# A change to a kernel

A Trainium2 kernel in raw Bass. Each change is traced through the code before it is run; then its result is given, and at the end why.

## The inputs

From the reference program:

~~~python
D_MODEL = 1024
BATCH = 1
SEQ = 256
DEPTH = 2
CHUNK = 64
Q_BLOCK = 128
HEAD_DIM = 64
A_HEADS = 8
A_KV_HEADS = 2
A_WINDOW = 128
A_WINDOW_CHUNKS = A_WINDOW // CHUNK
B_HEADS = 8
FORGET_BIAS_INIT = 2.0
C_HEADS = D_MODEL // (2 * HEAD_DIM)
A_Q = A_HEADS * HEAD_DIM
A_KV = A_KV_HEADS * HEAD_DIM
B_W = B_HEADS * HEAD_DIM
EVEN_IN = A_Q + 2 * A_KV + 3 * B_W + B_HEADS
EVEN_MIX = A_Q + B_W
C_QK = 2 * C_HEADS * HEAD_DIM
C_V = C_HEADS * 2 * HEAD_DIM
ODD_IN = 2 * C_QK + C_V
D_FF = 2816
N_EXPERTS = 8
TOP_K = 2
D_FF_EXPERT = 3584
MOE_BLOCK = 256
N_EVEN = (DEPTH + 1) // 2
N_ODD = DEPTH // 2
ALPHA = (2.0 * DEPTH) ** 0.25
BETA = (8.0 * DEPTH) ** -0.25
LN_EPS = 1e-5
RMS_EPS = 1e-5
NEG_INF = -1e30
kernel_name = "hybrid_swa_fox_diffattn_moe_deepnorm"
_drawn_inputs = setup_inputs
def setup_inputs(seed: int = 0) -> dict:
    key = jax.random.key(seed)
    ks = iter(jax.random.split(key, 32))
    def nrm(shape, scale):
        return scale * jax.random.normal(next(ks), shape, jnp.float32)
    D = D_MODEL
    return {
        "x": nrm((BATCH, SEQ, D), 1.0),
        "e_w_in": nrm((N_EVEN, D, EVEN_IN), D ** -0.5),
        "e_b_forget": FORGET_BIAS_INIT + nrm((N_EVEN, B_HEADS), 0.1),
        "e_sinks": nrm((N_EVEN, A_HEADS), 0.5),
        "e_w_out": nrm((N_EVEN, EVEN_MIX, D), BETA * EVEN_MIX ** -0.5),
        "e_ln1_g": 1.0 + nrm((N_EVEN, D), 0.02),
        "e_ln1_b": nrm((N_EVEN, D), 0.02),
        "e_w_gate": nrm((N_EVEN, D, D_FF), D ** -0.5),
        "e_w_up": nrm((N_EVEN, D, D_FF), D ** -0.5),
        "e_w_down": nrm((N_EVEN, D_FF, D), BETA * D_FF ** -0.5),
        "e_ln2_g": 1.0 + nrm((N_EVEN, D), 0.02),
        "e_ln2_b": nrm((N_EVEN, D), 0.02),
        "o_w_in": nrm((N_ODD, D, ODD_IN), D ** -0.5),
        "o_lambda_q1": nrm((N_ODD, HEAD_DIM), 0.1),
        "o_lambda_k1": nrm((N_ODD, HEAD_DIM), 0.1),
        "o_lambda_q2": nrm((N_ODD, HEAD_DIM), 0.1),
        "o_lambda_k2": nrm((N_ODD, HEAD_DIM), 0.1),
        "o_subln_g": 1.0 + nrm((N_ODD, 2 * HEAD_DIM), 0.02),
        "o_w_out": nrm((N_ODD, C_V, D), BETA * C_V ** -0.5),
        "o_ln1_g": 1.0 + nrm((N_ODD, D), 0.02),
        "o_ln1_b": nrm((N_ODD, D), 0.02),
        "o_w_router": nrm((N_ODD, D, N_EXPERTS), D ** -0.5),
        "o_w_gate": nrm((N_ODD, N_EXPERTS, D, D_FF_EXPERT), D ** -0.5),
        "o_w_up": nrm((N_ODD, N_EXPERTS, D, D_FF_EXPERT), D ** -0.5),
        "o_w_down": nrm((N_ODD, N_EXPERTS, D_FF_EXPERT, D), BETA * D_FF_EXPERT ** -0.5),
        "o_ln2_g": 1.0 + nrm((N_ODD, D), 0.02),
        "o_ln2_b": nrm((N_ODD, D), 0.02),
    }
def setup_inputs(seed=0):
    import zlib
    import numpy as np
    out = dict(_drawn_inputs(seed))
    spreads = {}
    factors = {'e_b_forget': 64.0,
     'e_sinks': 8.0,
     'o_lambda_q1': 3.264,
     'o_lambda_k1': 5.007,
     'o_lambda_q2': 3.233,
     'o_lambda_k2': 4.407,
     'o_subln_g': 7.521,
     'o_ln2_g': 7.793,
     'o_ln2_b': 7.844}
    for name, (base, spread) in spreads.items():
        noise = np.random.default_rng([zlib.crc32(name.encode()), seed]).standard_normal(out[name].shape)
        drawn = base * np.exp(spread * noise) if base else spread * noise
        out[name] = __import__('jax').numpy.asarray(drawn.astype(out[name].dtype))
    for name, factor in factors.items():
        out[name] = (out[name] * factor).astype(out[name].dtype)
    return out
~~~

## The kernel

This version passes the check below. Parts that the changes do not touch are left out, as marked.

~~~python
from contextlib import ExitStack
import numpy as np
import concourse.bass as bass
from concourse import mybir
ALU = mybir.AluOpType
ACT = mybir.ActivationFunctionType
AX_X = mybir.AxisListType.X
F32 = mybir.dt.float32
F32R = mybir.dt.float32r
I32 = mybir.dt.int32
P = 128
D = 1024
TOK = 256
TB = TOK // P
KT = D // P
CHUNK = 64
DH = 64
HEADS = 8
A_Q, A_KV, B_W = 512, 128, 512
D_FF = 2816
N_EXP = 8
D_FFE = 3584
ALPHA = 4.0 ** 0.25
EPS = 1e-5
LAMBDA_INIT = 0.8 - 0.6 * float(np.exp(-0.3))
BIG = 3.0e38
UNIT = 2048
FC = D_FF // 256
EC = D_FFE // 512
U_IN_E, U_OUT, U_FFN, U_IN_O = 10, 4, 3 * FC, 12
K_OUT_E = U_IN_E
K_FFN = K_OUT_E + U_OUT
K_IN_O = K_FFN + U_FFN
K_OUT_O = K_IN_O + U_IN_O
N_DENSE = K_OUT_O + U_OUT
PER_EXP = 6 * EC
SPLIT_AHEAD = 3
N_MOE = N_EXP * PER_EXP
N_PASS1 = N_MOE + SPLIT_AHEAD
DENSE_SLOTS = 7
SLOTS = 14
assert N_DENSE % DENSE_SLOTS == 0 and PER_EXP % SLOTS == 0
assert N_DENSE % SPLIT_AHEAD == 0 and PER_EXP % SPLIT_AHEAD == 0
FFN_ORDER = []
for _c in range(FC):
    FFN_ORDER += [("gate", _c), ("up", _c)] + ([("down", _c - 1)] if _c else [])
FFN_ORDER.append(("down", FC - 1))
# ... lines 48 to 63 stand in the diff
GROUPS = [("A", 0, 0), ("A", 1, 0), ("B", 0, 0), ("B", 1, 0),
          ("C", 0, 0), ("C", 1, 0), ("C", 0, 1), ("C", 1, 1)]
TR_BEFORE = [0]
for _kind, _qblk, _map in GROUPS:
    TR_BEFORE.append(TR_BEFORE[-1] + (2 * (_qblk + 1) if _kind != "C" or _map == 1 else 0))
WARM_START, WARM_FIRST, WARM_NORM = 9, 6, 12
WARM_ROUTE = 2
WARM_TURN = 4
def hidden_after(what, c):
    if what == "up" and c in (0, FC - 1):
        return c
    if what == "down" and c + 1 < FC - 1:
        return c + 1
    return None
def slope(h):
    return 2.0 ** (-(h + 1))
def dense_slot(k):
    if k < N_DENSE:
        return k % DENSE_SLOTS, k // DENSE_SLOTS + 1
    return moe_slot(k - N_DENSE)
def moe_slot(m):
    s = (m + DENSE_SLOTS) % SLOTS
# ... lines 86 to 92 stand in the diff
    with ExitStack() as ctx:
        def sb(name, shape, dt=F32):
            return ctx.enter_context(nc.sbuf_tensor(name, shape, dt))
        def sem(name):
            return ctx.enter_context(nc.semaphore(name))
        raw = sb("raw", [P, SLOTS * UNIT])
        whi = sb("whi", [P, SPLIT_AHEAD, UNIT], F32R)
        wlo = sb("wlo", [P, SPLIT_AHEAD, UNIT], F32R)
        x = sb("x", [P, TB, D])
        acc = sb("acc", [P, TB, D])
        xt = sb("xt", [P, KT, 2, TOK], F32R)
        xth, xtl = xt[:, :, 0, :], xt[:, :, 1, :]
        hth = sb("hth", [P, 512], F32R)
        htl = sb("htl", [P, 512], F32R)
        htmp = sb("htmp", [P, 512])
        work = sb("work", [P, 1280])
        con = sb("con", [P, C_END])
        wr = sb("wr", [P, KT, N_EXP])
        ohot_t = sb("ohot_t", [P, TOK], F32R)
        mx = sb("mx", [P, 2, 8])
        negm = sb("negm", [P, 2, 8])
        sm = sb("sm", [P, 4, 8])
        den = sb("den", [P, 2, 8])
        rec = sb("rec", [P, 2, 8])
        snk = sb("snk", [P, 3, 8])
        logf = sb("logf", [P, TB, 8])
        cumtok = sb("cumtok", [P, TB, 8])
        biasb = sb("biasb", [P, 8, BIAS_W])
        stats = sb("stats", [P, TB, 6])
        var = sb("var", [P, 2, 8])
        std = sb("std", [P, 2, 8])
        eps = sb("eps", [P, 1])
        lam = sb("lam", [P, 4])
        sub_g = sb("sub_g", [P, 1])
        posm = sb("posm", [P, TB, 17])
        gates = sb("gates", [P, TB, 17])
        flag = sb("flag", [1, 1], I32)
        slot_tok = sb("slot_tok", [P, 1], I32)
        cum_rows = nc.dram_tensor("cum_rows", (8, TOK), F32, kind="Internal").ap()
        pick_row = mx[:, 0, 0:2 * TB].bitcast(I32)
        pick_gate = rec[:, 0, 0:2 * TB]
        y_rows = nc.dram_tensor("y_rows", (N_EXP * P, D), F32, kind="Internal").ap()
        x_slots = nc.dram_tensor("x_slots", (N_EXP * P, D), F32, kind="Internal").ap()
        x_to = sb("x_to", [P, 2 * TB], I32)
        x_rows = nc.dram_tensor("x_rows", (TOK, D), F32, kind="Internal").ap()
        extra = raw[:, DENSE_SLOTS * UNIT:]
        qa = extra[:, 0:1024].rearrange("p (b t) -> p b t", t=TOK)
        ka = extra[:, 1024:1536].rearrange("p (b t) -> p b t", t=TOK)
        qb = extra[:, 1536:2560].rearrange("p (b t) -> p b t", t=TOK)
        kb = extra[:, 2560:3584].rearrange("p (b t) -> p b t", t=TOK)
        ve = extra[:, 3584:4864].rearrange("p (t n) -> p t n", t=TB)
        fz = extra[:, 5376:5520].rearrange("p (i n) -> p i n", n=16)
        qo = extra[:, 0:2048].rearrange("p (b t) -> p b t", t=TOK)
        ko = extra[:, 2048:4096].rearrange("p (b t) -> p b t", t=TOK)
        vo = extra[:, 4096:6144].rearrange("p (t n) -> p t n", t=TB)
        S = [extra[:, 6144 + 2048 * i:8192 + 2048 * i].rearrange("p (h n) -> p h n", h=8) for i in range(2)]
        spare = biasb[:, :, :].rearrange("p h n -> p (h n)")
        xg = spare[:, 2048:3072]
        PT2 = [extra[:, 10240 + 2048 * i:12288 + 2048 * i].rearrange("p (k n) -> p k n", k=2) for i in range(2)]
        PT = 2 * PT2 + [None, None, PT2[0], PT2[1]]
        PROB = 2 * S + [S[0], extra[:, 12288:14336].rearrange("p (h n) -> p h n", h=8), S[1], S[1]]
        def hidden(c):
            if c < FC - 1:
                return [t[:, :].rearrange("p (k n) -> p k n", k=2) for t in (hth, htl)]
            return xth[:, 0:2, :], xtl[:, 0:2, :]
        cum_t = biasb[0:8, 0, 0:TOK]
        cum_all = extra[:, 12288:14336].rearrange("p (h t) -> p h t", h=8)
        gb_extra = extra[:, 12288:14336].rearrange("p (i n) -> p i n", i=2)
        gb_last = raw[:, LAST_SLOT * UNIT:(LAST_SLOT + 1) * UNIT].rearrange("p (i n) -> p i n", i=2)
        y = work[:, 0:1024]
        gate_sum = htmp[:, :].rearrange("p (k n) -> p k n", k=2)
        up_sum = work[:, 256:768].rearrange("p (k n) -> p k n", k=2)
        picked = [spare[:, D * i:D * i + D] for i in range(3)] + [y]
        xo = raw[:, (LAST_SLOT + 1) * UNIT:(LAST_SLOT + 2) * UNIT].rearrange("p (t n) -> p t n", t=TB)
        bias = work[:, 0:B_END]
        xt_plain = [spare[:, 2048 - D * tb:3072 - D * tb].rearrange("p (k n) -> p k n", k=KT) for tb in range(TB)]
        lam_in = extra[:, 5520:5712].rearrange("p (i n) -> p i n", n=DH)
        lam_in2 = biasb[:, 0, 0:DH]
        ohot = work[:, 1024:1280].rearrange("p (t s) -> p t s", t=TB)
# ... lines 172 to 185 stand in the diff
        def hidden_move(engine, c, groups, done):
            for q in groups:
                for u in range(4):
                    engine.dma_start(h_moved[c % 2][32 * q:32 * q + 32, P * u:P * u + P],
                                     h_rows[c % 2][32 * u:32 * u + 32, P * q:P * q + P]).then_inc(done[c % 2], 16)
        h_turned = [acc[:, 0, 0:512], acc[:, 0, 512:1024]]
        def part_bank(q):
            return ps[(2, 3, 6, 5)[q]]
        def out_bank(nn):
            return ps[5 + nn][:, :].rearrange("p (k n) -> p k n", k=4)
        rt = [spare[:, 16 * i:16 * i + 16].rearrange("p (t n) -> p t n", t=TB) for i in range(16)]
        r1 = [spare[:, 256 + 2 * i:258 + 2 * i] for i in range(9)]
        ident = con[:, C_ID:C_ID + 128]
        tri = con[:, C_TRI:C_TRI + 128]
        ones = con[:, C_TRI + 128:C_TRI + 256]
        iota = con[:, C_IOTA:C_IOTA + 128]
        revidx = con[:, C_REV:C_REV + 8]
        ps = [ctx.enter_context(nc.psum_tensor(f"ps{i}", [P, 512], F32)) for i in range(8)]
        loaded = [sem(f"loaded{i}") for i in range(SLOTS)]
        first_in = sem("first_half_unit_in")
        q0_hi = sem("first_quarter_unit_hi_ready")
        q0_lo = sem("first_quarter_unit_lo_ready")
        q1_hi = sem("second_quarter_unit_hi_ready")
        q1_lo = sem("second_quarter_unit_lo_ready")
        q2_lo = sem("third_quarter_unit_lo_ready")
        second_in = sem("second_unit_first_half_in")
        second_hi = sem("second_unit_first_half_hi_ready")
        table_in = sem("other_consts_in")
        c_in = sem("consts_in")
        x_here = [sem(f"x_block{tb}_in") for tb in range(TB)]
        small_in = sem("small_rows_in")
        tables_in = sem("bias_and_router_in")
        gb_in = sem("gain_bias_in")
        hi_rdy = sem("hi_ready")
        lo_rdy = sem("lo_ready")
        w_used = sem("w_used")
        src_rdy = sem("src_ready")
        x_half = sem("x_first_half_ready")
        y_left = sem("branch_sum_left_halves_ready")
        xt_ps = sem("xt_in_psum")
        xth_rdy = sem("xth_ready")
        xtl_rdy = sem("xtl_ready")
        in_ev = sem("proj_evacuated")
        val_ps = sem("value_rows_of_first_block_in_psum")
        s_ps = sem("scores_in_psum")
        s_max = sem("scores_biased")
        neg_rdy = sem("negmax_ready")
        e_rdy = sem("exp_ready")
        snk_exp = sem("sink_exp_ready")
        tr_ps = sem("probs_t_in_psum")
        pt_ev = sem("probs_t_ready")
        o_ps = sem("attn_out_in_psum")
        o_ev = sem("attn_out_ready")
        fg_v = sem("forget_vector")
        fg_s = sem("forget_scalar")
        cum_ps = sem("cum_in_psum")
        cum_rdy = sem("cum_t_ready")
        cum_out = sem("cum_rows_written")
        cum_in = sem("cum_of_all_heads_in")
        bb_rdy = sem("b_bias_ready")
        lam_v = sem("lambda_sums")
        lam_s = sem("lambda_exps")
        zeroed = sem("zeroed")
        combined = sem("maps_combined")
        added = sem("norm_input_ready")
        mean_rdy = sem("mean_ready")
        sq_rdy = sem("head_squares_ready")
        var_rdy = sem("head_variances_ready")
        std_rdy = sem("std_ready")
        o_left = sem("first_block_left_heads_in_psum")
        fac_rdy = sem("head_factors_ready")
        head_left = sem("left_heads_ready")
        sum_rdy = sem("branch_sum_ready")
        f_part = sem("ffn_low_part_copied")
        f_gate = sem("ffn_gate_sum_ready")
        f_up = sem("ffn_up_sum_ready")
        f_silu = sem("ffn_silu")
        f_h = sem("ffn_hidden")
        f_hi = sem("ffn_hidden_hi")
        f_lo = sem("ffn_hidden_lo")
# ... lines 266 to 279 left out
        m_tr = sem("expert_hidden_t_in_psum")
        m_hi = sem("expert_hidden_hi")
        m_lo = sem("expert_hidden_lo")
        h_in = [sem(f"expert_hidden_first_half_moved_{i}") for i in range(2)]
        h_in2 = [sem(f"expert_hidden_second_half_moved_{i}") for i in range(2)]
# ... lines 285 to 347 left out
        def _(sp):
# ... lines 349 to 373 left out
            with sp.Fori(0, N_EXP - 1) as e:
                for j in range(PER_EXP):
# ... lines 376 to 378 left out
                    if j in MOVE_AT:
                        sp.wait_ge(m_h, e * EC + (MOVE_AT[j] + 1))
                        hidden_move(sp, MOVE_AT[j], (0, 1), h_in)
                    sp.wait_ge(lo_rdy, e * PER_EXP + (N_DENSE + j + 1))
                    load(w_moe[e * PER_EXP + (SLOTS + j)], moe_slot(SLOTS + j)[0])
            for m in range(SLOTS + (N_EXP - 1) * PER_EXP, N_MOE):
                if m == SLOTS + (N_EXP - 1) * PER_EXP + 4:
# ... lines 386 to 397 left out
            with sp.If(more > 0):
# ... lines 399 to 401 left out
                with sp.Fori(N_EXP, 2 * N_EXP - 1) as e:
                    for j in range(PER_EXP):
                        sp.wait_ge(lo_rdy, e * PER_EXP + (N_DENSE + j + 1))
                        load(w_moe[(e - N_EXP) * PER_EXP + (SLOTS + j)], moe_slot(SLOTS + j)[0])
                for m in range(SLOTS + (N_EXP - 1) * PER_EXP, N_PASS1):
# ... lines 407 to 413 left out
        def _(pool):
# ... lines 415 to 459 left out
            for n in range(1, N_EXP):
# ... lines 461 to 465 left out
                for c in range(MOVED):
                    pool.wait_ge(m_h, (n - 1) * EC + c + 1)
                    hidden_move(pool, c, (2, 3), h_in2)
# ... lines 469 to 488 left out
        def _(pe):
# ... lines 490 to 684 left out
            def mix(k, tb, first, last, lh, ll, parts=range(4)):
                h, l = as_rows(whi, k), as_rows(wlo, k)
                for i in parts:
                    r2, n = (i % 2, i // 2) if last else (i // 2, i % 2)
                    c = slice(n * 512, n * 512 + 512)
                    r = three(yb(tb, n)[:, :], lh(r2, tb), ll(r2, tb), h[:, r2, c], l[:, r2, c],
                              first and r2 == 0, last and r2 == 1)
                    if last and i == 1:
# ... lines 693 to 695 left out
                elif last:
# ... lines 697 to 738 left out
            def down(c, tb, k):
# ... lines 740 to 752 left out
            for i, (what, c) in enumerate(FFN_ORDER):
                k = K_FFN + i
                pe.wait_ge(lo_rdy, k + 1)
                if what == "down":
                    if c < FC - 2:
                        pe.wait_ge(f_lo, c + 1)
                        down(c, 0, k)
                        down(c, 1, k)
                    elif c == FC - 1:
                        pe.wait_ge(f_lo, c)
                        down(c - 1, 0, k - 1)
                        pe.wait_ge(f_lo, c + 1)
                        down(c, 0, k)
                        down(c - 1, 1, k - 1)
                        down(c, 1, k)
# ... lines 768 to 858 left out
                       start=False, stop=True).then_inc(sc_ps, 1)
            def scatter_last(n, nn):
                if nn == 0:
                    pe.wait_ge(oht_rdy, n - N_EXP + 1)
                    if n == N_EXP:
                        pe.wait_ge(y_first, 1)
                    else:
                        pe.wait_ge(yl_rdy, n - N_EXP + 1)
                else:
                    pe.wait_ge(ye_rdy, 2 * n + 1)
                for tb in range(TB):
                    mm(ps[TAIL_BANKS[2 * nn + tb]][:, :], ohot_t[:, tb * P:(tb + 1) * P], out_half(xth, nn),
                       start=True, stop=False)
                if nn == 1:
                    pe.wait_ge(yl_rdy, n - N_EXP + 1)
                for tb in range(TB):
                    mm(ps[TAIL_BANKS[2 * nn + tb]][:, :], ohot_t[:, tb * P:(tb + 1) * P], out_half(xtl, nn),
                       start=False, stop=True).then_inc(tail_ps, 1)
            def expert(e, last=False, again=False):
                def hidden_t(c):
                    pe.wait_ge(m_h, e * EC + (c + 1))
                    if c == 0 and again:
                        pe.wait_ge(sc_acc, e * 4 - (4 * N_EXP - 4))
                    for i in range(4):
                        r = pe.transpose(ps[4][:, i * P:(i + 1) * P], htmp[:, i * P:(i + 1) * P], ident)
                    r.then_inc(m_tr, 1)
                def down(c, half, j, r2, n):
                    hh, hl = expert_hidden(c, 2 * half + r2)
                    cc = slice(n * 512, n * 512 + 512)
                    return three(ps[5 + n][:, :], hh, hl, as_rows(whi, j)[:, r2, cc], as_rows(wlo, j)[:, r2, cc],
                                 c == 0 and half == 0 and r2 == 0, c == EC - 1 and half == 1 and r2 == 1)
                for j, (what, c, half) in enumerate(EXP_ORDER):
                    if j == 0:
                        pe.wait_ge(ga_left, e + 1)
                    if j == 1:
                        pe.wait_ge(ga_hi, e + 1)
                        pe.wait_ge(ga_lo, e + 1)
                    pe.wait_ge(lo_rdy, e * PER_EXP + (N_DENSE + j + 1))
                    if what == "down":
                        if half == 0:
                            pe.wait_ge(m_lo, e * EC + (c + 1))
                        if c == 0 and half == 0:
                            pe.wait_ge(ye_rdy, e * 2 + 1)
                        if last and j == PER_EXP - 2:
                            for r2 in range(2):
                                r = down(c, 0, j, r2, 0)
                        elif last and j == PER_EXP - 1:
                            for r2 in range(2):
                                r = down(c, 1, j, r2, 0)
                            r.then_inc(y_half, 1)
                            for r2 in range(2):
                                r = down(c, 0, j - 1, r2, 1)
                            scatter_last(N_EXP, 0)
                            for r2 in range(2):
                                r = down(c, 1, j, r2, 1)
                        else:
                            for i in range(4):
                                r = down(c, half, j, i // 2, i % 2)
                    else:
                        bank = ps[(0 if what == "gate" else 2) + c % 2]
                        h, l = as_half(whi, j), as_half(wlo, j)
                        for i in range(4):
                            kt = 4 * half + i
                            r = three(bank[:, :], xth[:, kt, 0:P], xtl[:, kt, 0:P], h[:, i, :], l[:, i, :],
                                      kt == 0, kt == KT - 1)
                    r.then_inc(w_used, 1)
                    if j == 1 and again:
                        scatter(e, 0)
                    if j == 3 and again:
                        scatter(e, 1)
                    if j == 5 and (last or again):
                        if again:
                            pe.wait_ge(sc_acc, e * 4 - (4 * N_EXP - 3))
                        else:
                            pe.wait_ge(oh_rdy, 2)
                        for tb in range(TB):
                            r = pe.transpose(ps[7][:, tb * P:(tb + 1) * P], ohot[:, tb, :], ident)
                        r.then_inc(oht_ps, 1)
                    if j == 8 and again:
                        pe.wait_ge(oht_rdy, e - (N_EXP - 2))
# ... lines 939 to 945 stand in the diff
            first_gather()
            with pe.Fori(0, N_EXP - 1) as e:
                expert(e)
            expert(N_EXP - 1, True)
            scatter_last(N_EXP, 1)
            pe.wait_ge(flag_rdy, 1)
            more = pe.value_load(flag[0:1, 0:1], min_val=0, max_val=1)
            with pe.If(more > 0):
                pe.wait_ge(tail_acc, 4)
                find_rows(N_EXP)
                turn_rows(N_EXP)
                with pe.Fori(N_EXP, 2 * N_EXP) as e:
                    expert(e, again=True)
                scatter_last(2 * N_EXP, 0)
                scatter_last(2 * N_EXP, 1)
            with pe.Else():
                pe.nop()
        @block.scalar
        def _(act):
            A = act.activation
            def hi(wait, used, j, slot):
                act.wait_ge(loaded[slot], wait)
                if used is not None:
                    act.wait_ge(w_used, used)
                A(unit(whi, j), raw[:, slot * UNIT:(slot + 1) * UNIT], ACT.Copy).then_inc(hi_rdy, 1)
            def split(k):
                s, n = dense_slot(k)
                hi(16 * n, k - SPLIT_AHEAD + 1 if k >= SPLIT_AHEAD else None, k, s)
            def splits(k):
                if k + 2 not in (K_FFN, K_IN_O, N_DENSE):
                    split(k + SPLIT_AHEAD)
            def turned(t, tiles=range(4)):
                for i in tiles:
                    tb, half, bank = tile_of(t, i)
                    act.wait_ge(xt_ps, 4 * t + i + 1)
                    A(xt_plain[tb][:, 4 * half:4 * half + 4, :] if t == 5 else
                      xth[:, 4 * half:4 * half + 4, tb * P:(tb + 1) * P],
                      ps[bank][:, :].rearrange("p (k n) -> p k n", k=4), ACT.Copy,
                      scale=sub_g[:, 0:1] if t == 4 else 1.0).then_inc(xth_rdy, 1)
            chained = [0]
            def link(r):
                chained[0] += 1
                r.then_inc(act_self, 1)
                act.wait_ge(act_self, chained[0])
            def root(i, v, n):
                A(std[:, i, 0:v.shape[1]], v, ACT.Sqrt, bias=eps[:, 0:1], scale=1.0 / n).then_inc(std_rdy, 1)
            def norm_root(n, tb):
                st = stats[:, tb, :]
                act.wait_ge(mean_rdy, 2 * n + tb + 1)
                link(A(spare[:, 1024:2048], acc[:, tb, :], ACT.Square, bias=st[:, 3:4], accum_out=st[:, 4:5]))
                root(tb, st[:, 4:5], D)
            def norm(k, n, t):
                A(stats[:, 0, 5:6], eps[:, 0:1], ACT.Sqrt)
                norm_root(n, 0)
                if t == 5:
                    turned(t, (0, 1))
                norm_root(n, 1)
                if t == 5:
                    split(k - 1 + SPLIT_AHEAD)
                    turned(t, (2, 3))
                else:
                    turned(t)
                    split(k - 1 + SPLIT_AHEAD)
            def exps(g):
                act.wait_ge(neg_rdy, g + 1)
                nk = P * (GROUPS[g][1] + 1)
                for h in range(8):
                    A(PROB[g][:, h, 0:nk], PROB[g][:, h, 0:nk], ACT.Exp, bias=negm[:, g % 2, h:h + 1],
                      accum_out=sm[:, g % 4, h:h + 1]).then_inc(e_rdy, 1)
                if GROUPS[g][0] == "A":
                    A(den[:, g % 2, :], den[:, g % 2, :], ACT.Exp).then_inc(snk_exp, 1)
            def probs_out(g):
                n = TR_BEFORE[g]
                if g == 1:
                    act.wait_ge(bb_rdy, 1)
                if g >= 2:
                    act.wait_ge(o_ps, min(g - 1, 4))
                for half in range(2):
                    for kt in range(GROUPS[g][1] + 1):
                        if (g, half, kt) == (7, 0, 1):
# ... lines 1026 to 1104 left out
            A(whi[:, 1, UNIT // 2:UNIT], raw[:, UNIT + UNIT // 2:2 * UNIT], ACT.Copy).then_inc(hi_rdy, 1)
            split(2)
            act.wait_ge(table_in, 16)
            for k in range(N_DENSE):
                if k < U_IN_E:
                    evac_even(k)
                if K_IN_O <= k < K_OUT_O:
                    evac_odd(k - K_IN_O)
                if k == K_FFN - 1:
                    norm(k, 0, 2)
                if K_FFN <= k < K_IN_O:
                    what, c = FFN_ORDER[k - K_FFN]
                    if what == "gate":
                        act.wait_ge(w_used, k + 1)
                        if c:
                            act.wait_ge(f_lo, c)
                        for b in range(2):
                            A(gate_sum[:, b, :], ps[b][:, TOK:], ACT.Copy).then_inc(f_part, 1)
                        act.wait_ge(f_gate, c + 1)
                        A(htmp[:, :], htmp[:, :], ACT.Silu).then_inc(f_silu, 1)
                    if what == "up":
                        act.wait_ge(w_used, k + 1)
                        if c:
                            act.wait_ge(f_h, c)
                        for b in range(2):
                            A(up_sum[:, b, :], ps[2 + b][:, TOK:], ACT.Copy).then_inc(f_part, 1)
                    n = hidden_after(what, c)
                    if n is not None:
                        act.wait_ge(w_used, k + 1)
                        act.wait_ge(f_h, n + 1)
                        if n == 0:
                            act.wait_ge(slots_zero, 2 * N_EXP * 16)
                        A(hidden(n)[0], gate_sum, ACT.Copy).then_inc(f_hi, 1)
                if k == K_IN_O - 1:
                    norm(k, 1, 3)
                if k == N_DENSE - 1:
                    norm(k, 2, 5)
                if k == 3:
                    act.wait_ge(cum_ps, 2)
                    A(cum_t, ps[7][0:8, 0:TOK], ACT.Copy).then_inc(cum_rdy, 1)
                if k == 1:
                    act.wait_ge(lam_v, 1)
                    A(lam[:, 0:2], lam[:, 0:2], ACT.Exp).then_inc(lam_s, 1)
                    act.wait_ge(fg_v, 1)
                    A(fz[:, 2, :], fz[:, 2, :], ACT.Exp, scale=-1.0).then_inc(fg_s, 1)
                if k not in (U_IN_E - 1, N_DENSE - 1):
                    splits(k)
                if k < U_IN_E:
                    between(0, k)
                if K_IN_O <= k < K_OUT_O:
                    between(1, k - K_IN_O)
                if k == 1:
                    act.wait_ge(fg_v, 2)
                    A(fz[:, 4, :], fz[:, 3, :], ACT.Ln).then_inc(fg_s, 1)
                if k == U_IN_E - 1:
                    even_end()
                if k == K_OUT_O - 2:
                    A(stats[:, 0, 5:6], eps[:, 0:1], ACT.Sqrt)
                if k == K_OUT_O - 1:
                    for tb in range(TB):
                        if tb == 1:
                            act.wait_ge(o_ps, VALUE_ORDER.index(7) + 1)
                            for h, o in enumerate(heads_in_psum(1)):
                                r = A(spare[:, (8 + h) * P:(9 + h) * P], o, ACT.Square, accum_out=var[:, 1, h:h + 1])
                            r.then_inc(sq_rdy, 1)
                        act.wait_ge(var_rdy, tb + 1)
                        root(tb, var[:, tb, :], P)
                        act.wait_ge(fac_rdy, tb + 1)
                        for h in range(4, 8):
                            r = A(acc[:, tb, h * P:(h + 1) * P], heads_in_psum(tb)[h], ACT.Copy,
                                  scale=std[:, tb, h:h + 1])
                        r.then_inc(src_rdy, 1)
                        turned(4, (2 * tb, 2 * tb + 1))
            split(N_DENSE - 1 + SPLIT_AHEAD)
            act.wait_ge(top_v, 1)
            A(r1[3], r1[2], ACT.Exp).then_inc(top_s, 1)
            def gathered(n):
                for q in range(2):
                    act.wait_ge(ga_ps, n + 1)
                    r = A(xth[:, 4 * q:4 * q + 4, 0:P], ps[1 + 2 * q][:, :].rearrange("p (k n) -> p k n", k=4), ACT.Copy)
# ... lines 1185 to 1190 stand in the diff
                else:
                    A(htmp[:, :], ps[c % 2][:, :], ACT.Silu).then_inc(m_silu, 1)
            def hidden_hi(e, c, moved=False):
                act.wait_ge(m_tr, e * EC + (c + 1))
                A(expert_hidden_all(c)[0], (h_turned[c % 2] if moved else ps[4][:, :]).rearrange("p (k n) -> p k n", k=4),
                  ACT.Copy).then_inc(m_hi, 1)
            def expert(e, last=False, again=False):
                for j, (what, c, half) in enumerate(EXP_ORDER):
# ... lines 1199 to 1205 stand in the diff
                            act.wait_ge(y_half, 1)
                            A(out_half(xth, 0), out_bank(0), ACT.Copy).then_inc(ye_rdy, 1)
                        act.wait_ge(w_used, e * PER_EXP + (N_DENSE + j + 1))
                        if not (last or again):
                            act.wait_ge(y_out, e * 16 + 16)
                        for nn in range(1 if last else 0, 2):
                            A(out_half(xth, nn) if last or again else y[:, nn * 512:(nn + 1) * 512].rearrange(
                                "p (k n) -> p k n", k=4), out_bank(nn), ACT.Copy).then_inc(ye_rdy, 1)
                    if j == 6 and last:
                        A(acc[:, :, :], x[:, :, :], ACT.Copy, scale=ALPHA).then_inc(acc_rdy, 1)
                    if j < PER_EXP - 3 or not last:
                        hi(e * (16 * (PER_EXP // SLOTS)) + 16 * n, e * PER_EXP + (N_DENSE + j + 1), j, s)
                    if j == 6 and (last or again):
                        act.wait_ge(oht_ps, e - (N_EXP - 2))
                        A(ohot_t[:, :], ps[7][:, 0:256], ACT.Copy).then_inc(oht_rdy, 1)
                    if (what, half) == ("up", 1) and c < EC - 1:
                        gated(e, j, c, not (last or again))
                    if (what, half) == ("gate", 1) and c and (last or again):
                        hidden_hi(e, c - 1)
                    if j in HIDDEN_AT and not (last or again):
                        hidden_hi(e, HIDDEN_AT[j], True)
                    if j == PER_EXP - 3 and not last:
                        gathered(e + 1)
                    if j == PER_EXP - 3 and last:
                        A(stats[:, 1, 5:6], eps[:, 0:1], ACT.Sqrt)
            for q in range(4):
                if q < 3:
                    act.wait_ge(g0_ps, q + 1)
                else:
                    act.wait_ge(ga_ps, 1)
                r = A(xth[:, 2 * q:2 * q + 2, 0:P], part_bank(q)[:, 0:2 * P].rearrange("p (k n) -> p k n", k=2), ACT.Copy)
                if q < 3:
                    r.then_inc(g0_hi, 1)
            r.then_inc(ga_hi, 1)
            A(stats[:, 1, 5:6], eps[:, 0:1], ACT.Silu)
            with act.Fori(0, N_EXP - 1) as e:
                expert(e)
            expert(N_EXP - 1, True)
            for tb in range(TB):
                norm_root(3, tb)
            more = act.value_load(flag[0:1, 0:1], min_val=0, max_val=1)
            with act.If(more > 0):
                for j in range(SPLIT_AHEAD):
                    s, n = moe_slot(N_MOE + j)
                    hi(16 * n, N_DENSE + N_MOE + j - SPLIT_AHEAD + 1, j, s)
                A(stats[:, 1, 5:6], eps[:, 0:1], ACT.Silu)
                gathered(N_EXP)
                with act.Fori(N_EXP, 2 * N_EXP) as e:
                    expert(e, again=True)
                A(stats[:, 1, 5:6], eps[:, 0:1], ACT.Sqrt)
                for tb in range(TB):
                    norm_root(4, tb)
            with act.Else():
                act.nop()
        @block.vector
        def _(dve):
            chained = [0]
            def link(r):
                chained[0] += 1
                r.then_inc(dve_self, 1)
                dve.wait_ge(dve_self, chained[0])
            def lo(count, j, slot):
                dve.wait_ge(hi_rdy, count)
                dve.tensor_tensor(unit(wlo, j), raw[:, slot * UNIT:(slot + 1) * UNIT],
                                  unit(whi, j).bitcast(F32), ALU.subtract).then_inc(lo_rdy, 1)
            def split(k):
                lo(k + 1, k, dense_slot(k)[0])
            def splits(k):
                if k + 2 not in (K_FFN, K_IN_O, N_DENSE):
                    split(k + SPLIT_AHEAD)
            def turned(t, tiles=range(4)):
                for i in tiles:
                    tb, half, bank = tile_of(t, i)
                    part = (slice(None), slice(4 * half, 4 * half + 4), slice(tb * P, (tb + 1) * P))
                    dve.wait_ge(xth_rdy, 4 * t + i + 1)
                    plain = ps[bank][:, :].rearrange("p (k n) -> p k n", k=4)
                    if t == 4:
                        dve.scalar_tensor_tensor(out=xtl[part], in0=plain, scalar=sub_g[:, 0:1],
                                                 in1=xth[part].bitcast(F32), op0=ALU.mult,
                                                 op1=ALU.subtract).then_inc(xtl_rdy, 1)
# ... lines 1286 to 1440 left out
            for k in range(N_DENSE):
# ... lines 1442 to 1447 left out
                if K_FFN <= k < K_IN_O:
                    what, c = FFN_ORDER[k - K_FFN]
                    if what != "down":
# ... lines 1451 to 1570 left out
            def expert_out_lo(n, last):
                for nn in range(2):
# ... lines 1573 to 1576 left out
                    elif last:
# ... lines 1578 to 1590 left out
            def rows_turned(n, half):
                if half == 0:
                    dve.wait_ge(ga_in, n * 64)
                else:
                    dve.wait_ge(m_h, n * EC - 1)
# ... lines 1596 to 1614 left out
            def gated(e, c, moved):
                dve.wait_ge(m_silu, e * EC + (c + 1))
                if moved:
# ... lines 1618 to 1622 left out
            def hidden_squares(e, c):
                dve.wait_ge(h_in[c % 2], e * (128 * MOVED // 2) + 128 * (c // 2 + 1))
                dve.wait_ge(h_in2[c % 2], e * (128 * MOVED // 2) + 128 * (c // 2 + 1))
                if c == 0:
                    dve.wait_ge(x_put, 16 * 2 * TB)
                if c > 1:
                    dve.wait_ge(m_lo, e * EC + (c - 1))
                dve.transpose(h_turned[c % 2].rearrange("p (f u s) -> p f u s", f=4, u=4),
                              h_moved[c % 2].rearrange("p (u f r) -> p f u r", f=4, u=4)).then_inc(m_tr, 1)
            def hidden_lo(e, c, moved=False):
                dve.wait_ge(m_hi, e * EC + (c + 1))
                h, l = expert_hidden_all(c)
                dve.tensor_tensor(l, (h_turned[c % 2] if moved else ps[4][:, :]).rearrange("p (k n) -> p k n", k=4), h.bitcast(F32),
# ... lines 1636 to 1642 left out
            def expert(e, last=False, again=False):
                for j, (what, c, half) in enumerate(EXP_ORDER):
                    if last and j in ROWS_AT:
                        gates_and_rows(ROWS_AT.index(j))
                    if last and j in PICK_AT:
                        picked_sum(PICK_AT.index(j))
                    if j == 1 and again:
                        scattered(e, 0)
                    if j == 3 and again:
                        scattered(e, 1)
                    if (what, half, c) == ("up", 1, EC - 1):
                        gated(e, c, False)
                    if j == PER_EXP - 5:
                        hidden_lo(e, EC - 1)
                    if j == PER_EXP - 1 and (last or again):
                        expert_out_lo(e, last)
                    if j < PER_EXP - 3 or not last:
                        lo(e * PER_EXP + (N_DENSE + j + SPLIT_AHEAD + 1), j, moe_slot(j + SPLIT_AHEAD)[0])
                    if (what, half) == ("up", 1) and c < EC - 1:
                        gated(e, c, not (last or again))
                    if j in SQUARES_AT and not (last or again):
                        hidden_squares(e, SQUARES_AT[j])
                    if j in REST_AT and not (last or again):
                        hidden_lo(e, REST_AT[j], True)
                    if j in ROWS_TURN and not (last or again):
                        rows_turned(e + 1, ROWS_TURN.index(j))
                    if j == 3 and last:
                        one_hot(e, e)
                    if j == 6 and again:
                        dve.wait_ge(oht_ps, e - (N_EXP - 2))
                        one_hot(e + 1, e + 1)
                    if j == 9 and again:
                        dve.wait_ge(ix_ps, e - (N_EXP - 2))
                        dve.tensor_copy(slot_tok[:, :], ps[7][:, 256:257]).then_inc(ix_rdy, 1)
                    if (what, half) == ("gate", 1) and c and (last or again):
                        hidden_lo(e, c - 1)
                    if j == PER_EXP - 3 and not last:
# ... lines 1680 to 1752 left out
            with dve.If(more > 0):
# ... lines 1754 to 1761 left out
                with dve.Fori(N_EXP, 2 * N_EXP) as e:
                    expert(e, again=True)
# ... lines 1764 to 1798 left out
def dense_stream(e_w_in, e_w_out, e_w_gate, e_w_up, e_w_down, o_w_in, o_w_out):
# ... lines 1800 to 1806 left out
    gate, up, down = col_units(e_w_gate), col_units(e_w_up), row_units(e_w_down)
    part = {"gate": gate, "up": up, "down": down}
# ... lines 1809 to 1812 left out
def expert_stream(w_gate, w_up, w_down):
    out = np.empty((N_MOE + SPLIT_AHEAD, P, UNIT), w_gate.dtype)
    for e in range(N_EXP):
        for j, (what, c, half) in enumerate(EXP_ORDER):
            if what == "down":
# ... lines 1818 to 1822 left out
            out[e * PER_EXP + j] = u.transpose(1, 0, 2).reshape(P, UNIT)
# ... lines 1824 to 1853 left out
~~~

## The check

Each version is built for the chip and then run in the instruction-level simulator with its race detector on. The run must end, and the outputs must be finite and agree with the reference within bounds. A version can fail by a data race, a semaphore race, a deadlock, NaN or inf, wrong values, a read of memory that it has not written, or a refusal by the build. The simulator fills memory that was never written with NaN and refuses most reads of bytes that still belong to an earlier tile.

## Change 1, to the kernel above

~~~diff
--- before.py
+++ after.py
@@ -48,16 +48,16 @@
 EXP_ORDER = []
 for _c in range(EC):
     EXP_ORDER += [("gate", _c, 0), ("gate", _c, 1), ("up", _c, 0), ("up", _c, 1)]
-    if _c > 1:
-        EXP_ORDER += [("down", _c - 2, 0), ("down", _c - 2, 1)]
-for _c in (EC - 2, EC - 1):
+    if _c > 2:
+        EXP_ORDER += [("down", _c - 3, 0), ("down", _c - 3, 1)]
+for _c in (EC - 3, EC - 2, EC - 1):
     EXP_ORDER += [("down", _c, 0), ("down", _c, 1)]
 MOVED = EC - 1
 UP_END = [EXP_ORDER.index(("up", _c, 1)) for _c in range(EC)]
 MOVE_AT = {UP_END[_c] + 4: _c for _c in range(MOVED)}
-SQUARES_AT = {UP_END[_c] + 5: _c for _c in range(MOVED)}
-HIDDEN_AT = {UP_END[_c] + 6: _c for _c in range(MOVED)}
-REST_AT = {UP_END[_c] + (6 if _c < 2 else 7): _c for _c in range(MOVED)}
+SQUARES_AT = {UP_END[_c] + 7: _c for _c in range(MOVED)}
+HIDDEN_AT = {UP_END[_c] + 8: _c for _c in range(MOVED)}
+REST_AT = {UP_END[_c] + 9: _c for _c in range(MOVED)}
 C_ID, C_TRI, C_QS, C_IOTA, C_REV, C_TOK, C_ROW, C_END = 0, 128, 384, 388, 516, 524, 526, 534
 BIAS_W = 384
 B_A, B_B, B_C, B_END = 0, 384, 768, 1152
@@ -86,7 +86,7 @@
     return s, (N_DENSE // DENSE_SLOTS if s < DENSE_SLOTS else 0) + m // SLOTS + 1
 LAST_SLOT = moe_slot(N_MOE - SLOTS)[0]
 TAIL_BANKS = (7, 4, 0, 2)
-ROWS_TURN = (PER_EXP - 11, PER_EXP - 10)
+ROWS_TURN = (PER_EXP - 13, PER_EXP - 11)
 PICK_AT = (26, 29, 32, 35)
 ROWS_AT = (0, 2, 4, 6, 8, 10, 12)
 def trunk(nc, x_in, w_dense, w_moe, cst, bias_cst, vec_rows, sinks, b_forget, lam_rows, subln, w_router, out):
@@ -172,14 +172,14 @@
         def out_half(t, nn):
             return t[:, 4 - 4 * nn:8 - 4 * nn, P:TOK]
         def expert_hidden(c, f):
-            if c < EC - 1 and c % 2 == 0:
+            if c % 3 == 2:
                 return hth[:, f * P:(f + 1) * P], htl[:, f * P:(f + 1) * P]
-            f0 = 4 if c < EC - 1 else 0
+            f0 = 4 * (c % 3)
             return xth[:, f0 + f, P:TOK], xtl[:, f0 + f, P:TOK]
         def expert_hidden_all(c):
-            if c < EC - 1 and c % 2 == 0:
+            if c % 3 == 2:
                 return [t[:, :].rearrange("p (k n) -> p k n", k=4) for t in (hth, htl)]
-            f0 = 4 if c < EC - 1 else 0
+            f0 = 4 * (c % 3)
             return [t[:, f0:f0 + 4, P:TOK] for t in (xth, xtl)]
         h_rows = [htmp[:, :], spare[:, 512:1024]]
         h_moved = [spare[:, 1024:1536], spare[:, 1536:2048]]
@@ -939,7 +939,7 @@
                         find_rows(e + 1)
                     if (what, half) == ("gate", 1) and c and (last or again):
                         hidden_t(c - 1)
-                    if j == PER_EXP - 5:
+                    if j == PER_EXP - 7:
                         hidden_t(EC - 1)
                     if j == PER_EXP - 3 and again:
                         turn_rows(e + 1)
@@ -1185,6 +1185,9 @@
                 r.then_inc(ga_hi, 1)
             def gated(e, j, c, moved):
                 act.wait_ge(w_used, e * PER_EXP + (N_DENSE + j + 1))
+                if moved and c > 1:
+                    act.wait_ge(h_in[c % 2], e * (128 * MOVED // 2) + 128 * (c // 2))
+                    act.wait_ge(h_in2[c % 2], e * (128 * MOVED // 2) + 128 * (c // 2))
                 if moved:
                     A(h_rows[c % 2].rearrange("p (q f r) -> p f q r", q=4, f=4),
                       ps[c % 2][:, :].rearrange("p (f q r) -> p f q r", q=4, f=4), ACT.Silu).then_inc(m_silu, 1)
@@ -1199,7 +1202,7 @@
                     s, n = moe_slot(j + SPLIT_AHEAD)
                     if (what, half, c) == ("up", 1, EC - 1):
                         gated(e, j, c, False)
-                    if j == PER_EXP - 5:
+                    if j == PER_EXP - 6:
                         hidden_hi(e, EC - 1)
                     if j == PER_EXP - 1:
                         if last:
~~~

### Trace

Step 1. The hunks, in order.
- `EXP_ORDER` delays the downs d0 to d3 to three chunks behind. `SQUARES_AT`, `HIDDEN_AT` and `REST_AT` move to `UP_END` + 7, 8 and 9.
- `ROWS_TURN` becomes (29, 31).
- `expert_hidden` and `expert_hidden_all` rotate over three buffers by `c % 3`: xth/xtl 0:4, xth/xtl 4:8, and hth/htl.
- PE issues `hidden_t(EC - 1)` (bank ps[4], semaphore `m_tr`) after j = 35 instead of 37.
- ACT `gated` gains waits on `h_in` and `h_in2` for moved chunks with c > 1.
- ACT `hidden_hi(e, EC - 1)` moves to j = 36. DVE `hidden_lo(e, EC - 1)` stays at `PER_EXP - 5` = 37.

Step 2. The tables for EC = 7, PER_EXP = 42, MOVED = 6.
- The chunks' gate/up units are 0-3, 4-7, 8-11, 12-15, 18-21, 24-27 and 30-33.
- The downs are d0 16-17, d1 22-23, d2 28-29, d3 34-35, d4 36-37, d5 38-39 and d6 40-41. That is 42 units, so the length is kept. `expert_stream` walks the same list, so weights and uses agree.
- `UP_END` = 3, 7, 11, 15, 21, 27, 33.
- `MOVE_AT` = 7, 11, 15, 19, 25, 31. Squares = 10, 14, 18, 22, 28, 34. Hidden = 11, 15, 19, 23, 29, 35. Rest = 12, 16, 20, 24, 30, 36.

Step 3. Does a rotated hidden buffer get overwritten before its down has read it? `hidden_hi` of c = 3 writes xth 0:4 at ACT j = 23, after `hi` has waited on `w_used` for unit 23; d0 ended at 17. For c = 4 at 29, d1 ended at 23. For c = 5 at 35, d2 ended at 29. For c = 6 at 36, ACT has waited in iteration 35 for unit 35, the end of d3, which read 0:4. Each `l` write follows its `m_hi`. The reuse is ordered.

Step 4. The last/again path: `hidden_hi(0)` at j = 5 now writes xth 0:4, which is `out_half(xth, 1)`. In the again path `scatter(e, 1)` follows unit 3 on PE, and `hidden_t(0)` follows unit 5. TensorE matmuls complete in program order, and `m_tr` gates ACT, so the write comes after the scatter. At the end, `out_half(xth, 0)` is 4:8 while d6 still reads 0:4; d4, the last reader of 4:8, ended at 37. No conflict there.

Step 5. The row and moved buffers.
- ACT `gated` c = 2 at j = 11 writes `h_rows[0]` after `h_in[0]` and `h_in2[0]` reach 384e + 128. Each of SP and Pool makes 2 × 4 DMAs × 16 = 128 per chunk, so the count is the full one for c = 0. For c = 4 it is 256, also right.
- SP issues move 0 at j = 7, long before ACT needs it, and Pool follows `m_h`, so no cycle appears.
- The unmoved c = 6 writes `htmp`. Its previous move was c = 4. `hidden_hi(4)` at ACT 29 waited on squares(4), which waited on both DMA semaphores.
- `h_moved[c % 2]`: move 2 needs `m_h` for chunk 2, `gated` at DVE 11, and squares(0) is at 10. The later pairs are 14/15, 18/21 and 22/27. Each square precedes the matching `gated`.
- `h_turned`: squares(2) waits on `m_lo` 7e + 1, rest(0) having been at 12. This closes as well.

Step 6. Could the downs starve? d0 at 16 needs rest(0) at 12; d3 at 34 needs rest at 24; d4 at 36 needs rest at 30; d5 at 38 needs rest at 36. DVE iteration 36 needs `hi_rdy` for unit 39, which needs unit 36 used, and unit 36 is d4. No cycle is formed.

Step 7. `m_tr` has two incrementing engines in a moved expert. DVE `hidden_squares` makes increments 7e + 1 to 7e + 6, by `.then_inc(m_tr, 1)` on the transpose. PE `hidden_t(6)` makes the seventh, by `r.then_inc(m_tr, 1)`. ACT counts them as one sequence: `act.wait_ge(m_tr, e * EC + (c + 1))`. Is PE's increment ordered after squares(5)?
- Before the change, `gated(e, 6)` stood at DVE j = 35 and squares(5) at 34. PE's `pe.wait_ge(m_h, e * EC + (c + 1))` for c = 6 therefore implied that squares(5) had been issued earlier on DVE, whose queue is strict FIFO.
- After the change, `gated(e, 6)` stands at DVE j = 33 and squares(5) still at 34. The `m_h` wait now says nothing about squares(5).

Step 8. Does any other wait on PE supply that order? Take e = 0.
- Unit 34 (d3) waits on `m_lo` 4, made at DVE 24.
- Unit 35 waits on `lo_rdy` N_DENSE + 36. `lo` in iteration j serves unit j + 3, so this is DVE iteration 32.
- `hidden_t(6)` then waits only on `m_h` 7; the `sc_acc` wait is for c == 0. The increment of `m_h` lies in left-out lines of DVE `gated`, but the printed call order puts that whole call before squares(5).

Nothing PE waits on is downstream of DVE iteration 34, where squares(5) follows `lo` for unit 37.

Step 9. Can PE really be first? squares(5) also waits for `h_in[1]` and `h_in2[1]` at 384. SP issues its half of move 5 only at its j = 31, and the Trainium skill's page on DMA engines gives about 2 us of fixed cost per DMA. DVE can sit in that wait while PE, with units 34 and 35 ready, finishes them and runs the transpose of `htmp`. `m_tr` then goes from 5 to 6 through PE's increment.

Step 10. The effect on ACT. At j = 35, `hidden_hi(e, 5, True)` waits for `m_tr` >= 6. Its own earlier wait, `w_used` for unit 35, does not involve squares(5). PE's seventh increment can meet the wait, and ACT then reads `h_turned[1]` while DVE has not written chunk 5, so stale chunk 3 values or a read/write overlap result. This is a wait that two unordered increments can meet, in every trip of `Fori(0, N_EXP - 1)`.

Step 11. The remaining places. `ROWS_TURN` half 1 at DVE 31 waits on `m_h` 7e + 6, supplied by `gated(5)` at 27; its buffers are in left-out lines. Bank ps[c % 2] is safe: unit 12 needs DVE iteration 9 and `gated(1)` was at 7. In the last and again experts all `m_tr` increments come from PE, so the fault is confined to the moved ones.

Step 12. Weighing. One fault stands: `m_tr` increments 6 (DVE) and 7 (PE) lost their order when `gated(6)` moved ahead of squares(5) and PE's transpose moved two units earlier. The missing ordering holds on every schedule, while wrong data or a data race on `h_turned[1]` would be its consequence on some. The forecast is a semaphore race on `m_tr` in the first expert.

Verdict before the run: it fails with a semaphore race (chance of passing: 7 in 100).

### Result

The version failed with a semaphore race.

~~~text
SemaphoreRace: Activation (I-7544) waits for semaphore $190 expert_hidden_t_in_psum >= 6, which can be met by PE (I-5152) (incremented it to 6) and also by DVE (I-9100) (incremented it to 7): on hardware the wait may pass after either.
~~~

## Trying a fix

Steps 7 to 10 found this fault. "Activation" is `hidden_hi(e, 5, True)` at j = 35, waiting for `m_tr` >= 6 in expert 0. DVE's `hidden_squares(e, 5)` and PE's `hidden_t(6)` are the two incrementers. PE must make its increment after that wait, so its transpose needs `m_hi` 7e + 6.

~~~diff
--- before.py
+++ after.py
@@ -941,4 +941,5 @@
                         hidden_t(c - 1)
                     if j == PER_EXP - 7:
+                        pe.wait_ge(m_hi, e * EC + (EC - 1))
                         hidden_t(EC - 1)
                     if j == PER_EXP - 3 and again:
~~~

`m_hi` 7e + 6 comes from `hidden_hi` of c = 5, which follows ACT's wait for `m_tr` 6, so PE's seventh increment is ordered behind it. The new risk is a cycle: ACT 35 and DVE 34 need units no later than 35 used, already finished on PE. The last and again experts make `m_hi` 6 at j = 31. A fault in the left-out lines of `rows_turned` could still show. Chance of passing: 85 in 100.

The patched version passed the check.

The pass confirms that the patch cures the race; the patched version was not run on a chip. It orders more than needed. "PE must make its increment after that wait" is false: an increment ordered after the sixth one is safe too, so a PE wait for `m_tr` 7e + 6 should serve. The `m_hi` wait also holds PE, and unit 36 behind it, for `hidden_hi` of c = 5. The retiming stays.

## Why change 1 failed

The rule is the check's: an increment that a wait does not count must be ordered after that wait, or after the increments that the wait does count. Before the change the second held: squares(5) stood at DVE j = 34, ahead of `gated(e, 6)` at j = 35 on one FIFO queue, and PE waited for the latter.

A chip would be harmed on some schedules: ACT could read `h_turned[1]` holding chunk 3 or half written (not run). That harm follows from the code.

The trace in hindsight. The forecast was right, by the real cause. Steps 7 and 8 decided it: two engines count on `m_tr`, and every PE wait lies before squares(5). Step 9's "goes from 5 to 6 through PE's increment" is the message's own order.

Step 12 is false in one part: it lays the lost order also to the fact that "PE's transpose moved two units earlier". At j = 37 PE would have waited for `lo_rdy` of unit 37, made in DVE iteration 34 ahead of squares(5). That place would not have restored the order; `gated(6)` passing squares(5) suffices for the fault.

Steps 8 and 11 touch left-out lines, on `m_h` inside `gated` and on the row buffers. The message supports step 8. The pass of the patched version showed no fault in the row buffers, but their lines cannot be recounted here.

To carry over. When a retiming moves calls within an engine's loop and one semaphore counts increments from two engines, recheck each wait: an increment that it does not count must still be ordered after that wait, or after the increments that it counts.
